# A change to a kernel

A Trainium2 kernel in Tile for eight cores. Each change is traced through the code before it is run; then its result is given, and at the end why.

## The inputs

From the reference program:

~~~python
D_MODEL = 1024
BATCH = 1
SEQ = 1024
DEPTH = 1
HEAD_DIM = 64
H_HGRN = 4
H_GLA = 6
H_RWKV = 6
W_HGRN = H_HGRN * HEAD_DIM
W_GLA = H_GLA * HEAD_DIM
W_RWKV = H_RWKV * HEAD_DIM
MIX_WIDTH = W_HGRN + W_GLA + W_RWKV
GLA_GATE_RANK = 16
GLA_GATE_NORMALIZER = 16.0
RWKV_DECAY_RANK = 64
RWKV_ICLR_RANK = 64
RWKV_GATE_RANK = 128
RWKV_GN_EPS = 64e-5
N_HGRN_COLS = 4 * W_HGRN
N_GLA_COLS = 4 * W_GLA + GLA_GATE_RANK
N_RWKV_COLS = 3 * W_RWKV + RWKV_DECAY_RANK + RWKV_ICLR_RANK + RWKV_GATE_RANK
N_IN = N_HGRN_COLS + N_GLA_COLS + N_RWKV_COLS
RWKV_SPLITS = [W_RWKV, 2 * W_RWKV, 3 * W_RWKV, 3 * W_RWKV + RWKV_DECAY_RANK,
               3 * W_RWKV + RWKV_DECAY_RANK + RWKV_ICLR_RANK]
D_FF = 4 * D_MODEL
CHUNK = 64
LN_EPS = 1e-5
RMS_EPS = 1e-5
F_MIN = 1e-30
DEEPNORM_ALPHA = (2.0 * DEPTH) ** 0.25
DEEPNORM_BETA = (8.0 * DEPTH) ** -0.25
kernel_name = "hybrid_hgrn2_gla_rwkv7_deepnorm_adaln"
_first_inputs = setup_float32
_narrow_inputs = setup_float32
~~~

The reference program's inputs, by name, type and shape, before any split over the cores:

~~~text
x: bfloat16 [1, 1024, 1024]
c: bfloat16 [1, 1024]
hgrn_lb_logits: bfloat16 [1, 256]
ada_w: bfloat16 [1, 1024, 6144]
ada_b: bfloat16 [1, 6144]
w_in: bfloat16 [1, 1024, 3984]
hgrn_norm_g: bfloat16 [1, 256]
gla_alpha_up: bfloat16 [1, 16, 384]
gla_alpha_b: bfloat16 [1, 384]
gla_norm_g: bfloat16 [1, 384]
rwkv_mu: bfloat16 [1, 1408]
rwkv_w0: bfloat16 [1, 384]
rwkv_w_up: bfloat16 [1, 64, 384]
rwkv_a0: bfloat16 [1, 384]
rwkv_a_up: bfloat16 [1, 64, 384]
rwkv_g_up: bfloat16 [1, 128, 384]
rwkv_k_k: bfloat16 [1, 384]
rwkv_k_a: bfloat16 [1, 384]
rwkv_r_k: bfloat16 [1, 6, 64]
rwkv_gn_g: bfloat16 [1, 384]
rwkv_gn_b: bfloat16 [1, 384]
w_out: bfloat16 [1, 1024, 1024]
ln1_g: bfloat16 [1, 1024]
ln1_b: bfloat16 [1, 1024]
mlp_w_up: bfloat16 [1, 1024, 4096]
mlp_w_down: bfloat16 [1, 4096, 1024]
ln2_g: bfloat16 [1, 1024]
ln2_b: bfloat16 [1, 1024]
~~~

## The kernel

This version passes the check below. Parts that the changes do not touch are left out, as marked.

~~~python
import contextlib
import numpy as np
import ml_dtypes
import concourse.bass as bass
from concourse import mybir
from concourse.libnrt import PhysicalAddress, get_dma_mask_from_physical, logical_to_physical_core_id
from concourse.kernels.custom_comms.mesh import tile_mesh_allgather_device
F32 = mybir.dt.float32
BF = mybir.dt.bfloat16
A = mybir.AluOpType
AF = mybir.ActivationFunctionType
AX = mybir.AxisListType
G8 = [list(range(8))]
ALPHA = 2.0 ** 0.25
P = 128
def input_shard_spec():
    return {}
def _level_mask(h):
    s = np.arange(P)[:, None]
    t = np.arange(P)[None, :]
    return ((s // h) % 2 == 0) & ((t // h) % 2 == 1) & (s // (2 * h) == t // (2 * h))
def _diag_mask(g):
    s = np.arange(P)[:, None]
    t = np.arange(P)[None, :]
    return (s // g == t // g) & (s <= t)
def _consts():
    s = np.arange(P)[:, None]
    t = np.arange(P)[None, :]
    first = [np.eye(P), (s // 64 == t // 64)]
    rest = [s <= t, s < t]
    for l in range(7):
        m = _level_mask(1 << l).T.reshape(P, -1, 2, 1 << l)[:, :, 0, :].reshape(P, 64)
        rest.append(m)
    rest += [_diag_mask(16), _level_mask(64), _level_mask(32), _level_mask(16)]
    rest += [_diag_mask(64), _level_mask(64)]
    f = np.concatenate([np.asarray(m, np.float32) for m in first], 1)
    r = np.concatenate([np.asarray(m, np.float32) for m in rest], 1)
    tbl = np.zeros((8, P, 10), np.float32)
    for pid in range(8):
        tbl[pid, :, 0:8] = (np.arange(8) < pid)[None, :]
        tbl[pid, :, 8] = float(pid > 0)
        if pid > 0:
            tbl[pid, pid - 1, 9] = 1.0
    return f.astype(ml_dtypes.bfloat16), r.astype(ml_dtypes.bfloat16), tbl
NSLOT = 9
NMK = 2 * P + 7 * 64 + 6 * P
MH = 2 * P + 7 * 64
MG = MH + 4 * P
LNEXP = "natural_log_exp_and_others"
def kernel(tc, ins, outs):
    nc = tc.nc
    V, S, PE, PL = nc.vector, nc.scalar, nc.tensor, nc.gpsimd
    out = outs[0]
    cf, cr, tblnp = _consts()
    cf_d = nc.inline_tensor(cf, name="cfirst")
    cr_d = nc.inline_tensor(cr, name="crest")
    tbl_d = nc.inline_tensor(tblnp, name="ctbl")
    pid = nc.partition_id()
    st = contextlib.ExitStack()
    cp = st.enter_context(tc.sbuf_pool(name="cp", bufs=1))
    wp = st.enter_context(tc.sbuf_pool(name="wp", bufs=NSLOT))
    ps = st.enter_context(tc.psum_pool(name="ps", bufs=1))
    acc = st.enter_context(tc.psum_pool(name="acc", bufs=1))
    mixs = contextlib.ExitStack()
    mp = mixs.enter_context(tc.sbuf_pool(name="mp", bufs=1))
    def T(pool, shape, dt, name, tag=None, bufs=None):
        kw = {}
        if tag is not None:
            kw["tag"] = tag
        if bufs is not None:
            kw["bufs"] = bufs
        return pool.tile(shape, dt, name=name, **kw)
    def F3(name, shape=None, g=""):
        return T(mp, shape or [P, 3, P], F32, name, "f384" + g, 3)
    def B3(name, shape=None, g=""):
        return T(mp, shape or [P, 3, P], BF, name, "b384" + g, 2)
    def PS(shape, name, dt=F32, g=False):
        return ps.tile(shape, dt, name=name, tag="psg" if g else "psr", bufs=2 if g else 4)
    def after(later, *earlier):
        for e in earlier:
            tc.add_manual_dep(later.ins, e.ins.name, mybir.DependencyInfo(mybir.DependencyClass.NoSync, mybir.DependencyReason.SCHED_ONLY), reason="table order")
    fl = lambda t: t.rearrange("p a b -> p (a b)")
    def dep(later, earlier):
        tc.add_manual_dep(later.ins, earlier.ins.name, mybir.DependencyInfo(mybir.DependencyClass.Sync, mybir.DependencyReason.DATA), reason="dma order")
    def warm_pe(n, src, w=512):
        t = ps.tile([P, 512], F32, name="pwm", tag="psr", bufs=4)
        for _ in range(n):
            PE.matmul(t[:, 0:w], ident, src, start=True, stop=True)
    sync = nc.sync
    wdmas = []
    def wslot(name):
        return wp.tile([P, 4096], BF, name=name, tag="w")
    def wdma(o, i, after=None):
        d = sync.dma_start(out=o, in_=i)
        if len(wdmas) >= 2:
            dep(d, wdmas[-2])
        if after is not None:
            dep(d, after)
        wdmas.append(d)
        return d
    def load_cols(w, c0, n, name, after=None):
        t = wslot(name)
        v = t[:, 0:8 * n].rearrange("p (k n) -> p k n", k=8)
        wdma(v, w[:, c0:c0 + n].rearrange("(k p) n -> p k n", p=P), after)
        return v
    w_in = ins["w_in"][0]
    crow = T(mp, [8, P], BF, "crow")
    cst = T(cp, [P, 2 * P], BF, "cst")
    xt = T(cp, [P, 1024], BF, "xt")
    xlast = T(mp, [8, 1024], BF, "xlast")
    tbl = T(cp, [P, 10], F32, "tbl")
# ... lines 112 to 116 left out
    gup = T(mp, [P, 384], BF, "gup")
    mk = T(mp, [P, NMK], BF, "mk")
    warm = T(cp, [P, 1], F32, "warm")
    lnb = T(cp, [P, 1], F32, "lnb")
    zr = T(cp, [1, 640], BF, "zr")
    V.memset(warm[:], 0.0)
    V.memset(lnb[:], float(10 * np.log(2.0)))
    V.memset(zr[:], 0.0)
    S.activation(warm[:], warm[:], AF.Tanh)
# ... lines 126 to 130 left out
    RB = 2576
# ... lines 132 to 142 left out
    ident = cst[:, 0:P]
# ... lines 144 to 206 left out
    X = T(mp, [P, 6, P], BF, "X")
    XT = T(mp, [P, 6, P], BF, "XT")
# ... lines 209 to 245 left out
    for k in range(8):
        o_, i_ = hT(k)[:, 1:129], px[k % 2][:, k // 2, :]
        if k % 2:
            S.activation(o_, i_, AF.Identity, scale=s1p[:, k:k + 1], bias=sh1[:, k:k + 1])
        else:
            V.tensor_scalar(o_, i_, s1p[:, k:k + 1], sh1[:, k:k + 1], A.mult, A.add)
    def zero_bank(dst):
        n = dst.shape[-1]
        PE.matmul(dst, zr[:, 512:640], zr[:, 0:n], start=True, stop=False, skip_group_check=True)
    oa = [acc.tile([P, 512], F32, name="oa%d" % i) for i in range(2)]
    zero_bank(oa[0][:])
    zero_bank(oa[1][:])
    def oacc(head, lhsT, rhs, w=64):
        c0 = head * 64
        b, o = divmod(c0, 512)
        assert o + w <= 512
        PE.matmul(oa[b][:, o:o + w], lhsT, rhs, start=False, stop=False, skip_group_check=True)
    def zfm(w, c0, n, name, halo):
        nb = n // P
        q = 129 if halo else P
        t = PS([P, 3 if halo else 4, q], name, g=not halo)
        for b in range(nb):
            for k in range(8):
                PE.matmul(t[:, b, :], w[:, k, c0 + b * P:c0 + (b + 1) * P], hT(k)[:, 129 - q:129], start=(k == 0), stop=(k == 7))
        return t
    def ztm(w, c0, n, name):
        t = PS([P, 512], name, g=True)
        for k in range(8):
            PE.matmul(t[:, 0:n], hT(k)[:, 1:129], w[:, k, c0:c0 + n], start=(k == 0), stop=(k == 7))
        return t
    sh = {}
    def shift_mix(z, nb, r0, name, tag):
        t1 = T(mp, [P, 3, P], F32, name + "_t", "smt", 2)
        o = T(mp, [P, nb, P], BF, name, tag)
        for b in range(nb):
            S.activation(t1[:, b, :], z[:, b, 1:129], AF.Copy, scale=omu[:, r0 + b:r0 + b + 1])
        for b in range(nb):
            V.scalar_tensor_tensor(o[:, b, :], z[:, b, 0:128], mu[:, r0 + b:r0 + b + 1], t1[:, b, :], A.mult, A.add)
        return o
    def rwkv():
        zx = zfm(w_hx, 0, 256, "zx", True)
        hx = shift_mix(zx, 2, 9, "hx", "hx")
        S.activation(th[0:64, :], hx[0:64, 0, :], AF.Tanh)
        V.tensor_copy(hax[0:64, :], hx[64:128, 0, :])
# ... lines 290 to 297 left out
        zrr = zfm(w_r, 0, 384, "zrr", True)
        km = shift_mix(zk, 3, 3, "km", "A1")
        kkr = T(mp, [P, 3, P], BF, "kkr", "A2")
        ksq = B3("ksq")
        rm = shift_mix(zrr, 3, 0, "rm", "rm")
        zv = zfm(w_v, 0, 384, "zv", True)
        for b in range(3):
            V.tensor_scalar(kkr[:, b, :], km[:, b, :], prm[:, 11 + b:12 + b], None, A.mult)
        V.tensor_tensor(ksq[:], kkr[:], kkr[:], A.mult)
        pss = PS([P, 3, P], "pss")
        PE.matmul(pss[:], bones, ksq[:], start=True, stop=True)
        tw = F3("tw")
        ta = B3("ta")
        t1_ = S.activation(tw[:], pw[:], AF.Tanh, scale=0.5)
        t2_ = S.activation(sg[:], hx[:, 1, :], AF.Tanh, scale=0.5)
        t3_ = S.activation(ta[:], pa[:], AF.Tanh, scale=0.5)
        pl1 = S.preload_act_table_set(LNEXP)
        after(pl1, t1_, t2_, t3_)
        vm = shift_mix(zv, 3, 6, "vm", "A4")
        sgb = T(mp, [P, P], BF, "sgb")
        PL.tensor_scalar(sgb[:], sg[:], 0.5, 0.5, A.mult, A.add)
        DC = 0.5 * float(np.exp(-0.5))
        lw = F3("lw")
        V.tensor_scalar(lw[:], tw[:], 1.0, -DC, A.add, A.mult)
        kss = F3("kss")
        V.tensor_scalar(kss[:], pss[:], 1e-24, None, A.max)
        bb = T(mp, [P, 3, P], F32, "bb", "B1")
        V.tensor_tensor_scan(fl(bb[:]), fl(rst[:]), fl(lw[:]), 0.0, A.mult, A.add)
        krs = B3("krs")
        ln1_ = S.activation(kss[:], kss[:], AF.Ln, scale=float(2 ** 20))
        after(ln1_, pl1)
        sh["pl1"], sh["ln1"] = pl1, S.activation(krs[:], kss[:], AF.Exp, scale=-0.5, bias=lnb[:])
        dd = T(mp, [P, 3, P], F32, "dd", "B2")
        V.tensor_tensor(dd[:], bb[:], bb[:, :, 63:64].to_broadcast([P, 3, P]), A.subtract)
        ai = T(mp, [P, 3, P], BF, "ai", "A9")
        V.tensor_scalar(ai[:], ta[:], 0.5, 0.5, A.mult, A.add)
# ... lines 334 to 342 left out
        AR = T(mp, [P, 3, 2, P], BF, "AR")
# ... lines 344 to 355 left out
        for h in range(6):
# ... lines 357 to 360 left out
            PE.matmul(pg[:, 256:512], Kh[r:r + 64, b, :], rhs, start=True, stop=True)
            S.copy(Gm[:, h, :].rearrange("p (a b) -> p a b", b=P)[:, 0:4:3, :], pg[:].rearrange("p (a b) -> p a b", b=P)[:, 0:4:3, :])
            V.tensor_tensor(Gm[:, h, 128:384], pg[:, 128:384], mk[:, 0:256], A.mult)
            PL.tensor_tensor(Gm[:, h, 384:512], Gm[:, h, 384:512], mk[:, 0:P], A.mult)
        yield
        D1 = T(mp, [P, 3], F32, "D1")
# ... lines 367 to 376 left out
            PL.tensor_scalar(BKe[:, 0, b, :], Bh[:, b, :], D2[:, b:b + 1], None, A.mult)
            bke = PL.tensor_scalar(BKe[:, 1, b, :], Kh[:, b, :], D2[:, b:b + 1], None, A.mult)
        tb = T(mp, [P, 3, P], BF, "tb")
        after(PL.tensor_tensor(tb[:], rm[:], kn[:], A.mult), bke)
        for b in range(3):
            PL.tensor_scalar(tb[:, b, :], tb[:, b, :], prm[:, 17 + b:18 + b], None, A.mult)
        dP = T(mp, [P, 3, 64], F32, "dP")
        for b in range(3):
            PL.tensor_scalar(dP[:, b, :], idc[:], Pd[:, b:b + 1], None, A.mult)
        ZA = T(mp, [P, 6, P], BF, "ZA")
        vt = T(mp, [P, 6, 64], BF, "vt")
        BKt = T(mp, [P, 2, 384], BF, "BKt")
        def half(t, l, odd):
            return t.rearrange("p a (c two w) -> p a c two w", two=2, w=1 << l)[:, :, :, odd, :]
        def tm_copies():
            pt1 = PS([P, 6, P], "pt1", BF)
            for b in range(3):
                PE.transpose(pt1[:, b, :], ARs[:, b, 0, :], ident)
                PE.transpose(pt1[:, 3 + b, :], vm[:, b, :], ident)
            S.copy(ZA[:, :, 64:128], pt1[:, 0:3, :].rearrange("p a (h k) -> p (a h) k", h=2))
            S.copy(vt[:].rearrange("p h k -> p (h k)"), fl(pt1[:, 3:6, :]))
        def tm_copies2():
            pt2 = PS([P, 6, P], "pt2", BF)
            for b in range(3):
                PE.transpose(pt2[:, b, :], BKe[:, 0, b, :], ident)
                PE.transpose(pt2[:, 3 + b, :], BKe[:, 1, b, :], ident)
            S.copy(BKt[:].rearrange("p a b -> p (a b)"), fl(pt2[:]))
            pz = PS([P, 6, 64], "pz")
            for h in range(6):
                PE.matmul(pz[:, h, :], Gm[:, h, 256:384], vt[:, h, :], start=True, stop=True)
            S.copy(ZA[:, :, 0:64], pz[:])
        for l in range(0, 7):
            h = 1 << l
            cw = lambda t: t.rearrange("p a (c w) -> p a c w", w=h)
            m = mk[:, 2 * P + 64 * l:2 * P + 64 * l + 64].unsqueeze(1).to_broadcast([P, 3, 64])
            for g in range(2):
                hs = slice(3 * g, 3 * g + 3)
# ... lines 414 to 418 left out
                if l < 6:
                    pxx = PS([P, 3, 64], "pxx")
                    for j in range(3):
                        PE.matmul(pxx[:, j, :], ident, half(X[:, hs], l, 0)[:, j], start=True, stop=False)
                        PE.matmul(pxx[:, j, :], XT[:, 3 * g + j, :], ue[:, j], start=False, stop=True)
                pxt = PS([P, 3, 64], "pxt")
                for j in range(3):
                    PE.matmul(pxt[:, j, :], Ut[:, l, 3 * g + j, :], half(XT[:, hs], l, 1)[:, j], start=True, stop=True)
                if l < 6:
                    S.copy(half(X[:, hs], l, 0), cw(pxx[:]))
                xo = half(XT[:, hs], l, 1)
                V.tensor_tensor(xo, xo, cw(pxt[:]), A.add)
# ... lines 431 to 437 left out
        for g in range(2):
            psw = PS([P, 3, P], "psw")
            for j in range(3):
                PE.matmul(psw[:, j, :], XT[:, 3 * g + j, :], ZA[:, 3 * g + j, :], start=True, stop=True)
            V.tensor_copy(Wt[:, 3 * g:3 * g + 3, :], psw[:, :, 64:128])
            S.copy(SA0[:, 3 * g:3 * g + 3, :], psw[:, :, 0:64])
        XR = T(mp, [P, 3, 2, 64], BF, "XR")
        pmm = PS([P, 3, P], "pmm")
# ... lines 446 to 448 left out
        for b in range(3):
            vp = vt[:, 2 * b:2 * b + 2, :].rearrange("p h k -> p (h k)")
            sp = SA0[:, 2 * b:2 * b + 2, :].rearrange("p h k -> p (h k)")
            PE.matmul(puu[:, b, :], BKt[:, 1, b * P:(b + 1) * P], vp, start=True, stop=False)
            PE.matmul(puu[:, b, :], BKt[:, 0, b * P:(b + 1) * P], sp, start=False, stop=True)
        for r in (0, 64):
            V.tensor_tensor(XR[r:r + 64, :, 0, :], pmm[r:r + 64, :, r:r + 64], dP[r:r + 64], A.add)
        for r in (0, 64):
            S.copy(XR[r:r + 64, :, 1, :], puu[r:r + 64, :, r:r + 64])
        XRall = T(mp, [P, 8, 384], BF, "XRall")
        tile_mesh_allgather_device(tc, XRall[:], XR[:].rearrange("p a c b -> p (a c b)"), "R p f -> S p R f", replica_groups=G8, stream="r")
        yield
        pq = PS([P, 3, P], "pq")
        PE.matmul(pq[:], ident, ARs[:, :, 1, :], start=True, stop=False, skip_group_check=True)
        for h in range(6):
            b, r = h // 2, 64 * (h % 2)
            PE.matmul(pq[r:r + 64, b, :], Wt[:, h, :], Gm[:, h, 128:256], start=False, stop=False, skip_group_check=True)
        Qt = T(mp, [P, 3, P], BF, "Qt")
        S.copy(Qt[:], pq[:])
        for h in range(6):
            oacc(10 + h, Gm[:, h, 384:512], vt[:, h, :])
            oacc(10 + h, Gm[:, h, 128:256], SA0[:, h, :])
        yield
        pbn = PS([P, 6], "pbn")
        for b in range(3):
            PE.matmul(pbn[:, 2 * b:2 * b + 2], tb[:, b, :], bones[:, 0:P:64], start=True, stop=True)
        bon = T(mp, [P, 6], F32, "bon")
        V.tensor_copy(bon[:], pbn[:])
        pgt = PS([P, 384], "pgt")
        PE.matmul(pgt[:], sgb[:], gup[:], start=True, stop=True)
        gtt = B3("gtt", [P, 384])
        S.copy(gtt[:], pgt[:])
        gadd = T(mp, [P, 384], BF, "gadd")
        V.tensor_tensor(gadd[:].rearrange("p (h k) -> p h k", h=6), vt[:], bon[:].unsqueeze(2).to_broadcast([P, 6, 64]), A.mult)
        V.tensor_tensor(gadd[:], gadd[:], boff["rwkv_gn_b"], A.add)
        V.tensor_tensor(gadd[:], gadd[:], gtt[:], A.mult)
        V.tensor_tensor(gmr[:, 640:1024], boff["rwkv_gn_g"], gtt[:], A.mult)
        sh["gadd"] = gadd
        yield
        xr = XRall[:].rearrange("p c (a t b) -> p c a t b", a=3, t=2)
        sh["gate"] = V.tensor_copy(Sall[:, 1], xr[:, 0, :, 1, :])
        for c in range(1, 7):
            for r in (0, 64):
                psn = PS([P, 3, 64], "psn")
                PE.matmul(psn[r:r + 64], ident[r:r + 64, r:r + 64], xr[r:r + 64, c, :, 1, :], start=True, stop=False, skip_group_check=True)
                for b in range(3):
                    PE.matmul(psn[r:r + 64, b, :], xr[r:r + 64, c, b, 0, :], Sall[r:r + 64, c, b, :], start=False, stop=False, skip_group_check=True)
                (V.tensor_copy if r == 0 else S.copy)(Sall[r:r + 64, c + 1], psn[r:r + 64])
            yield
        sh["Qt"] = Qt
    def rwkv_fin():
        for r in (0, 64):
            (V.tensor_copy if r == 0 else S.copy)(Sb[r:r + 64, :, r:r + 64], Sall[r:r + 64, bass.ds(pid, 1), :, :].rearrange("p o a b -> p (o a) b"))
        for b in range(3):
            oacc(10 + 2 * b, sh["Qt"][:, b, :], Sb[:, b, :], w=P)
    Sall = T(mp, [P, 8, 3, 64], BF, "Sall")
    PL.memset(Sall[:, 0], 0.0)
    XG = T(mp, [P, 330], BF, "XG")
    bend = T(mp, [P, 5], F32, "bend")
    gmr = T(mp, [P, 1024], BF, "gmr")
    qins = {}
    def logsig(src, n, name):
        au = F3(name + "_a", [P, n, P], "g")
        S.activation(au[:], src, AF.Abs)
        S.activation(au[:], au[:], AF.Exp, scale=-1.0)
        after(S.activation(au[:], au[:], AF.Ln, bias=1.0), sh["pl3"])
        V.scalar_tensor_tensor(fl(au[:]), fl(src), 0.0, fl(au[:]), A.min, A.subtract)
        return au
    def gla(name, n, q, k, lg, ls, vtok, head0, pair0, levels, g, m0):
        A_ = lambda i: ("A%d" % i) if name == "g" else None
        nl = len(levels)
        b = T(mp, [P, n, P], F32, name + "_b", "B1" if name == "g" else "B2")
        V.tensor_tensor_scan(fl(b[:]), fl(rst[:, 0:n, :]), fl(lg[:]), 0.0, A.mult, A.add)
        V.tensor_scalar(bend[:, pair0:pair0 + n], b[:, :, 127], ls, None, A.mult)
        Ei = T(mp, [P, n, 2, P], BF, name + "_Ei")
        for p_ in range(n):
            S.activation(Ei[:, p_, 1, :], b[:, p_, :], AF.Exp, scale=-ls, bias=bend[:, pair0 + p_:pair0 + p_ + 1])
        ke = T(mp, [P, n, P], BF, name + "_ke", A_(4))
        V.tensor_tensor(ke[:], k[:], Ei[:, :, 1, :], A.mult)
        yield
        pk = PS([P, n, P], name + "_pk", BF, g=True)
        for p_ in range(n):
            PE.transpose(pk[:, p_, :], ke[:, p_, :], ident)
        kt = T(mp, [P, n, P], BF, name + "_kt", A_(6))
        S.copy(kt[:], pk[:])
        pu = PS([P, n, P], name + "_pu", g=True)
        for p_ in range(n):
            PE.matmul(pu[:, p_, :], kt[:, p_, :], vtok[:, p_ * P:(p_ + 1) * P], start=True, stop=True)
        xg = XG[:, 0:320].rearrange("p (a v) -> p a v", a=5)
        S.copy(xg[0:64, pair0:pair0 + n, :], pu[0:64, :, 0:64])
        V.tensor_copy(xg[64:128, pair0:pair0 + n, :], pu[64:128, :, 64:128])
        yield
        D = T(mp, [P, nl + 1, n, P], F32, name + "_D", "gD")
        bv = b[:].rearrange("p a (c w) -> p (a c) w", w=g)
        PL.tensor_tensor(D[:, 0].rearrange("p a (c w) -> p (a c) w", w=g), bv, bv[:, :, g // 2 - 1:g // 2].to_broadcast([P, n * P // g, g]), A.subtract)
        V.tensor_scalar(D[:, 0], D[:, 0], 43.0 / ls, -43.0 / ls, A.min, A.max)
        for li, h in enumerate(levels, 1):
            bv = b[:].rearrange("p a (c w) -> p (a c) w", w=2 * h)
            dv = D[:, li].rearrange("p a (c w) -> p (a c) w", w=2 * h)
            rf = bv[:, :, h - 1:h].to_broadcast([P, n * 64 // h, h])
            V.tensor_tensor(dv[:, :, h:2 * h], bv[:, :, h:2 * h], rf, A.subtract)
            PL.tensor_tensor(dv[:, :, 0:h], rf, bv[:, :, 0:h], A.subtract)
        E = T(mp, [P, nl + 2, n, P], BF, name + "_E", "gE")
        S.activation(E[:, 0:nl + 1], D[:], AF.Exp, scale=ls)
        S.activation(E[:, nl + 1], D[:, 0], AF.Exp, scale=-ls)
        yield
        S.activation(Ei[:, :, 0, :], b[:], AF.Exp, scale=ls)
        qin = T(mp, [P, n, P], BF, name + "_qin", A_(5))
        PL.tensor_tensor(qin[:], q[:], Ei[:, :, 0, :], A.mult)
        qins[name] = qin
        qh = T(mp, [P, nl + 1, n, P], BF, name + "_qh")
        kh = T(mp, [P, nl + 1, n, P], BF, name + "_kh")
        f4 = lambda t: t.rearrange("p a b c -> p a (b c)")
        V.tensor_tensor(f4(qh[:]), f4(E[:, 0:nl + 1]), fl(q[:]).unsqueeze(1).to_broadcast([P, nl + 1, n * P]), A.mult)
        PL.tensor_tensor(f4(kh[:]), f4(E[:, 1:nl + 2]), fl(k[:]).unsqueeze(1).to_broadcast([P, nl + 1, n * P]), A.mult)
        yield
        nm_ = nl + 1
        sm = T(mp, [P, n, 2, nm_, P], BF, name + "_sm")
        for p_ in range(n):
            for r in range(2):
                pc = PS([P, nm_, P], name + "_pc", g=True)
                for i in range(nm_):
                    ki = nl if i == 0 else i - 1
                    PE.matmul(pc[:, i, :], kh[64 * r:64 * r + 64, ki, p_, :], qh[64 * r:64 * r + 64, i, p_, :], start=True, stop=True)
                sv = sm[:, p_, r].rearrange("p a b -> p (a b)")
                mv = mk[:, m0:m0 + nm_ * P]
                V.tensor_tensor(sv, pc[:].rearrange("p a b -> p (a b)"), mv, A.mult)
            yield
            if p_ > 0:
                av(p_ - 1, sm, nm_, head0, vtok)
        av(n - 1, sm, nm_, head0, vtok)
        yield
    def av(p_, sm, nm_, head0, vtok):
        for r in range(2):
            hd = 2 * p_ + r
            for i in range(nm_):
                oacc(head0 + hd, sm[:, p_, r, i, :], vtok[:, hd * 64:hd * 64 + 64])
    def silu_gate(t, z, n, normg, dst, name):
        t2 = B3(name + "_t2", [P, n], g="g")
        V.scalar_tensor_tensor(t2[:], t, 1.0, z, A.add, A.mult)
        PL.tensor_scalar(dst, t2[:], 0.5, None, A.mult)
        PL.tensor_tensor(dst, dst, normg, A.mult)
    def glah():
        zg_r = ztm(w_gr, 0, 384, "zg_r")
        pha = PS([16, P], "pha", g=True)
        for k in range(8):
            PE.matmul(pha[:], w_gr[:, k, 384:400], hT(k)[:, 1:129], start=(k == 0), stop=(k == 7))
        hal = T(mp, [17, P], BF, "hal")
        V.memset(hal[:], 1.0)
        S.copy(hal[0:16, :], pha[:])
        yield
        zh_i = ztm(w_hi, 0, 512, "zh_i")
        hv = T(mp, [P, 256], BF, "hv", "A9")
        S.copy(hv[:], zh_i[:, 0:256])
        yield
        pl2 = S.preload_act_table_set("exp_and_others")
        after(pl2, sh["ln1"])
        sgl_t = F3("sgl_t", [P, 384], g="g")
        t1_ = S.activation(sgl_t[:], zg_r[:, 0:384], AF.Tanh, scale=0.5)
# ... lines 608 to 610 left out
        silu_gate(shg_t[:], zh_i[:, 256:512], 256, boff["hgrn_norm_g"], gmr[:, 0:256], "shg")
        zh_q = zfm(w_hq, 0, 512, "zh_q", False)
        tq = F3("tq", [P, 2, P], g="g")
        t3_ = S.activation(tq[:], zh_q[:, 0:2, :], AF.Tanh, scale=0.5)
        pl3 = S.preload_act_table_set(LNEXP)
        for t_ in (t1_, t2_, t3_):
            after(t_, pl2)
            after(pl3, t_)
        sh["pl3"] = pl3
        yield
        hq = T(mp, [P, 2, P], BF, "hq", "A7")
        hq0 = B3("hq0", [P, 2, P], g="g")
        V.scalar_tensor_tensor(fl(hq0[:]), fl(tq[:]), 1.0, fl(zh_q[:, 0:2, :]), A.add, A.mult)
        PL.tensor_scalar(hq[:], hq0[:], 0.5 * 0.125, None, A.mult)
        hlog = logsig(zh_q[:, 2:4, :], 2, "hl")
        hkx = F3("hkx", [P, 2, P], g="g")
        V.tensor_tensor(hkx[:], hlog[:], zh_q[:, 2:4, :], A.subtract)
        hk = T(mp, [P, 2, P], BF, "hk", "A8")
        S.activation(hk[:], hkx[:], AF.Exp)
        V.tensor_scalar(hlog[:], hlog[:], float(np.log(1e-30)), None, A.max)
        yield
        pal = PS([P, 3, P], "pal", g=True)
# ... lines 633 to 635 left out
        yield
        zg_k = zfm(w_gk, 0, 384, "zg_k", False)
        gk = T(mp, [P, 3, P], BF, "gk", "A1")
        S.copy(gk[:], zg_k[:, 0:3, :])
        yield
        zg_v = ztm(w_gv, 0, 384, "zg_v")
        gv = T(mp, [P, 384], BF, "gv", "A3")
        S.copy(gv[:], zg_v[:, 0:384])
        yield
        gq = T(mp, [P, 3, P], BF, "gq", "A2")
        gh = gla("h", 2, hq, hk, hlog, 1.0, hv, 0, 3, [64, 32, 16], 16, MH)
        gg = gla("g", 3, gq, gk, glog, 1.0 / 16.0, gv, 4, 0, [64], 64, MG)
        for g_ in (gh, gg, gh, gg):
            next(g_)
            yield
        V.tensor_copy(XG[:, 320:325], bend[:])
        V.tensor_tensor(XG[:, 325:330], bend[:], XG[:, 320:325], A.subtract)
        XGall = T(mp, [P, 8, 330], BF, "XGall")
        tile_mesh_allgather_device(tc, XGall[:], XG[:], "R p f -> S p R f", replica_groups=G8, stream="g")
        sh["XGall"] = XGall
        yield "sent"
        zg_q = zfm(w_gq, 0, 384, "zg_q", False)
        S.mul(gq[:], zg_q[:, 0:3, :], 0.125)
        yield
        for g_ in (gh, gh, gg, gg):
            next(g_)
            yield
        sh["gh"], sh["gg"] = gh, gg
    def coefs():
        XGall = sh["XGall"]
        cm = tbl[:, 0:8]
        lp = T(mp, [P, 5, 8], F32, "lp")
        V.tensor_tensor(lp[:], XGall[:, :, 320:325].rearrange("p c a -> p a c"), XGall[:, :, 325:330].rearrange("p c a -> p a c"), A.add)
        V.tensor_tensor(lp[:], lp[:], cm.unsqueeze(1).to_broadcast([P, 5, 8]), A.mult)
        rst8 = T(cp, [P, 5, 8], F32, "rst8")
        V.memset(rst8[:], 1.0)
        V.memset(rst8[:, :, 0:1], 0.0)
        ic = T(mp, [P, 5, 8], F32, "ic")
        V.tensor_tensor_scan(fl(ic[:]), fl(rst8[:]), fl(lp[:]), 0.0, A.mult, A.add)
        V.tensor_tensor(ic[:], ic[:, :, 7:8].to_broadcast([P, 5, 8]), ic[:], A.subtract)
        S.activation(ic[:], ic[:], AF.Exp)
        cf_ = T(mp, [P, 5, 8], F32, "cf_")
        V.tensor_tensor(cf_[:], ic[:], cm.unsqueeze(1).to_broadcast([P, 5, 8]), A.mult)
        Wc = T(mp, [P, 5, 7, 64], BF, "Wc", "big")
        for p_ in range(5):
            eng = V if p_ in (0, 1, 2) else PL
            eng.tensor_tensor(Wc[:, p_], XGall[:, 0:7, p_ * 64:p_ * 64 + 64], cf_[:, p_, 0:7].unsqueeze(2).to_broadcast([P, 7, 64]), A.mult)
        yield
        pws = PS([P, 5, 64], "pws")
        for c in range(7):
            PE.matmul(pws[:], ident, Wc[:, :, c, :], start=(c == 0), stop=(c == 6))
        yield
        V.tensor_copy(Sw[0:64, :, 0:64], pws[0:64])
        S.copy(Sw[64:128, :, 64:128], pws[64:128])
        for p_ in range(5):
            src = qins["g"][:, p_, :] if p_ < 3 else qins["h"][:, p_ - 3, :]
            oacc(4 + 2 * p_ if p_ < 3 else 2 * (p_ - 3), src, Sw[:, p_, :], w=P)
    def modrest():
        pm2 = PS([P, 4], "pm2", g=True)
# ... lines 695 to 711 left out
        yield
    def fold(pieces, eng=None):
        for i in pieces:
            k, n = divmod(i, 2)
            (eng or V).tensor_tensor(wo[n][:, k, :], wo[n][:, k, :], gbc1[:, n * 512:(n + 1) * 512], A.mult)
    s2p = T(cp, [P, 8], F32, "s2p")
# ... lines 718 to 721 left out
    def gate_bcast(i, dst):
        for hf in range(2):
            pgb = PS([P, 4, P], "pgb")
            for j in range(4):
                c_ = i * 8 + hf * 4 + j
                PE.matmul(pgb[:, j, :], g1p[:, c_:c_ + 1].to_broadcast([P, P]), ident, start=True, stop=True)
            S.copy(dst[:, hf * 512:(hf + 1) * 512], fl(pgb[:]))
    R, G, M2 = rwkv(), glah(), modrest()
    def step(g, n=1):
        for _ in range(n):
            if next(g, "end") == "end":
                return
    step(R, 16)
    step(G, 7)
    step(M2, 1)
    step(G, 5)
    step(R)
    step(G, 1)
    step(R)
    step(G, 100)
    oT = T(cp, [P, 8, P], BF, "oT")
    og = T(mp, [P, 1024], BF, "og", "xlast")
    osq = T(mp, [P, 16, 64], BF, "osq", "big")
    ssm = T(mp, [P, 16], F32, "ssm")
    var = T(mp, [P, 16], F32, "var")
    rs = T(mp, [P, 16], F32, "rs")
    on = T(mp, [P, 16, 64], BF, "on", "h_qh")
    onf = on[:].rearrange("p h k -> p (h k)")
    mean = T(mp, [P, 6], F32, "mean")
    msq = T(mp, [P, 6], F32, "msq")
    hd = lambda t: t.rearrange("p (h k) -> p h k", k=64)
    oA, oB, oR = hd(oa[0][:]), hd(oa[1][:, 0:128]), hd(oa[1][:, 128:512])
    aI = T(mp, [P, 2, P], BF, "aI")
    AH = 1.1875
    PL.tensor_scalar(aI[:, 0, :], ident, AH, None, A.mult)
    PL.tensor_scalar(aI[:, 1, :], ident, ALPHA - AH, None, A.mult)
    def out_part(k0, k1):
        poT = PS([P, k1 - k0, P], "poT", BF)
        for k in range(k0, k1):
            PE.transpose(poT[:, k - k0, :], og[:, k * P:(k + 1) * P], ident)
        V.tensor_copy(oT[:, k0:k1], poT[:])
        for n in range(2):
            for k in range(k0, k1):
                PE.matmul(po[n][:], oT[:, k, :], wo[n][:, k, :], start=False, stop=(k == 7), skip_group_check=True)
    po = []
    def norm_g():
        po.extend(PS([P, 512], "po", g=True) for n in range(2))
        for n in range(2):
            for i in range(2):
                PE.matmul(po[n][:], aI[:, i, :], xt[:, n * 512:(n + 1) * 512], start=(i == 0), stop=False, skip_group_check=True)
        for sl, src in ((slice(0, 8), oA), (slice(8, 10), oB)):
            S.activation(osq[:, sl], src, AF.Square)
        V.tensor_reduce(ssm[:, 0:10], osq[:, 0:10], AX.X, A.add)
        V.tensor_scalar(var[:, 0:10], ssm[:, 0:10], 1.0 / 64, 1e-5, A.mult, A.add)
        after(S.activation(var[:, 0:10], var[:, 0:10], AF.Ln), sh["pl3"])
        S.activation(rs[:, 0:10], var[:, 0:10], AF.Exp, scale=-0.5)
        yield
        for sl, src in ((slice(0, 8), oA), (slice(8, 10), oB)):
            n = src.shape[1]
            V.tensor_tensor(on[:, sl], src, rs[:, sl].unsqueeze(2).to_broadcast([P, n, 64]), A.mult)
        V.tensor_tensor(og[:, 0:640], onf[:, 0:640], gmr[:, 0:640], A.mult)
        yield
    def norm_r():
        S.activation(osq[:, 10:16], oR, AF.Square)
        V.tensor_reduce(mean[:], oR, AX.X, A.add)
        V.tensor_scalar(mean[:], mean[:], 1.0 / 64, None, A.mult)
        V.tensor_reduce(ssm[:, 10:16], osq[:, 10:16], AX.X, A.add)
        V.tensor_tensor(msq[:], mean[:], mean[:], A.mult)
        V.scalar_tensor_tensor(var[:, 10:16], ssm[:, 10:16], 1.0 / 64, msq[:], A.mult, A.subtract)
        V.tensor_scalar(var[:, 10:16], var[:, 10:16], 0.0, 64e-5, A.max, A.add)
        after(S.activation(var[:, 10:16], var[:, 10:16], AF.Ln), sh["pl3"])
        S.activation(rs[:, 10:16], var[:, 10:16], AF.Exp, scale=-0.5)
        V.tensor_tensor(on[:, 10:16, :], oR, mean[:].unsqueeze(2).to_broadcast([P, 6, 64]), A.subtract)
        V.tensor_tensor(onf[:, 640:1024], onf[:, 640:1024], gmr[:, 640:1024], A.mult)
        V.tensor_tensor(on[:, 10:16, :], on[:, 10:16, :], rs[:, 10:16].unsqueeze(2).to_broadcast([P, 6, 64]), A.mult)
        V.tensor_tensor(og[:, 640:1024], onf[:, 640:1024], sh["gadd"][:], A.add)
    ET = mybir.EngineType
    C, NG = coefs(), norm_g()
    step(sh["gh"], 4)
    with tc.manual_schedule(engines={ET.PE, ET.DVE, ET.Activation, ET.Pool}):
        step(M2, 1)
        step(C)
        step(M2, 1)
        fold(range(0, 8), PL)
        step(R)
        step(C, 1)
        step(sh["gg"])
        step(R)
        step(C, 1)
        step(sh["gg"])
        step(R)
        step(sh["gg"])
        step(R)
        step(sh["gg"])
        fold(range(8, 10))
        step(R)
        step(NG)
        step(R)
        step(NG)
        fold(range(10, 12))
        step(R, 2)
        rwkv_fin()
        out_part(0, 5)
        norm_r()
        fold(range(12, 16))
        out_part(5, 8)
        warm_pe(12, xt[:, 0:512])
    wu = []
    for n in range(8):
        wu.append(load_cols(ins["mlp_w_up"][0], n * 512, 512, "w_u", sh["gate"] if n == 1 else None))
    mixs.close()
    fp = st.enter_context(tc.sbuf_pool(name="fp", bufs=1, reuse_waits="tile"))
    wp2 = st.enter_context(tc.sbuf_pool(name="wp2", bufs=8, reuse_waits="tile"))
    wd = []
    for hf in range(2):
        for n in range(4):
            t = wp2.tile([P, 4096], BF, name="w_d", tag="w2")
            v = t[:].rearrange("p (k n) -> p k n", k=8)
            wdma(v, ins["mlp_w_down"][0, n * 1024:(n + 1) * 1024, hf * 512:(hf + 1) * 512].rearrange("(k p) n -> p k n", p=P))
            wd.append(v)
    lnp = T(fp, [P, 4, 1024], BF, "lnp")
    for i, nm in enumerate(("ln1_g", "ln1_b", "ln2_g", "ln2_b")):
        nc.scalar.dma_start(out=lnp[:, i, :], in_=ins[nm][0:1, :].to_broadcast([P, 1024]))
    eps = T(fp, [P, 1], F32, "eps")
    V.memset(eps[:], 1e-5)
    def ln_scale(stt, name):
        ag = T(fp, [P, 2], F32, name + "_ag")
        V.bn_aggr(ag[:], stt.rearrange("p a b -> p (a b)"))
        r = T(fp, [P, 3], F32, name + "_r")
        after(S.activation(r[:, 0:1], ag[:, 1:2], AF.Ln, bias=eps[:]), sh["pl3"])
        S.activation(r[:, 1:2], r[:, 0:1], AF.Exp, scale=-0.5)
        V.scalar_tensor_tensor(r[:, 2:3], ag[:, 0:1], -1.0, r[:, 1:2], A.mult, A.mult)
        return ag[:, 0:1], r[:, 1:2], r[:, 2:3]
# ... lines 855 to 858 left out
    n1 = [T(fp, [P, 512], BF, "n1%d" % n) for n in range(2)]
    V.tensor_scalar(n1[0][:], po[0][:], mu1, rs1, A.subtract, A.mult)
    S.activation(n1[1][:], po[1][:], AF.Identity, scale=rs1, bias=nb1)
    h2 = [T(fp, [P, 4, P], BF, "h2%d" % n) for n in range(2)]
    for n in range(2):
        pxx1 = PS([P, 4, P], "pxx1", BF)
        for k in range(4):
            PE.transpose(pxx1[:, k, :], n1[n][:, k * P:(k + 1) * P], ident)
        for k in range(4):
            c = 4 * n + k
            if n:
                S.activation(h2[n][:, k, :], pxx1[:, k, :], AF.Identity, scale=hsc[:, c:c + 1], bias=hbi[:, c:c + 1])
            else:
                V.tensor_scalar(h2[n][:, k, :], pxx1[:, k, :], hsc[:, c:c + 1], hbi[:, c:c + 1], A.mult, A.add)
    aT = T(fp, [P, 32, P], BF, "aT")
# ... lines 874 to 876 left out
    for i in range(2):
        PL.memset(fl(oall[i][:]), 0.0)
    for n in range(8):
        pu = PS([P, 4, P], "pup")
# ... lines 881 to 894 left out
    for i, (c0, w) in enumerate(((0, 512), (512, 256), (768, 256))):
        pd = acc.tile([P, 512], F32, name="pd", tag="oa%d" % (i % 2))
# ... lines 897 to 904 left out
    n2 = T(fp, [P, 1024], BF, "n2")
    V.tensor_scalar(n2[:, 0:512], t2[:, 0:512], mu2, rs2, A.subtract, A.mult)
    S.activation(n2[:, 512:1024], t2[:, 512:1024], AF.Identity, scale=rs2, bias=nb2)
    x2 = [T(fp, [P, 512], BF, "x2%d" % i) for i in range(2)]
# ... lines 909 to 936 left out
~~~

## The check

Each version is built for the chip and then run in the instruction-level simulator with its race detector on. The run must end, and the outputs must be finite and agree with the reference within bounds. A version can fail by a data race, a semaphore race, a deadlock, NaN or inf, wrong values, a read of memory that it has not written, or a refusal by the build. The simulator fills memory that was never written with NaN and refuses most reads of bytes that still belong to an earlier tile. Tile gives a tile its slot at its first write; tiles of one tag take their slots in the order in which the code first writes them, while other ready work may be reordered; a deadlock over slots is found when the kernel is built. The race detector takes semaphore waits and drains, with what follows from them, as order. Queue order serves between TensorE's matmuls and transposes, except in the row-tile case below; on another engine it does not order a compute instruction's write after an earlier compute instruction's read, whatever the distance. It also counts as data races, when nothing orders them, two engines on one PSUM bank and 32-partition quadrant, reads included; two matmuls from different row tiles of one tiling mode into one bank and quadrant; and two Pool instructions in which different Q7 cores both read or both write the same 16 partitions, the cores being counted from each operand's start partition. A wait on an engine's compute instruction covers its earlier compute instructions. Most reads of SBUF or PSUM bytes last written under another tensor's name are refused, padding included.

## Change 1, to the kernel above

~~~diff
--- before.py
+++ after.py
@@ -31,8 +31,9 @@
     for l in range(7):
         m = _level_mask(1 << l).T.reshape(P, -1, 2, 1 << l)[:, :, 0, :].reshape(P, 64)
         rest.append(m)
-    rest += [_diag_mask(16), _level_mask(64), _level_mask(32), _level_mask(16)]
-    rest += [_diag_mask(64), _level_mask(64)]
+    for m in (_diag_mask(16), _level_mask(32), _level_mask(16), _diag_mask(64)):
+        rest.append(np.concatenate([m[0:64, 0:64]] * 2, 0))
+    rest.append(np.eye(P) - (s // 64 == t // 64) / 64.0)
     f = np.concatenate([np.asarray(m, np.float32) for m in first], 1)
     r = np.concatenate([np.asarray(m, np.float32) for m in rest], 1)
     tbl = np.zeros((8, P, 10), np.float32)
@@ -43,9 +44,10 @@
             tbl[pid, pid - 1, 9] = 1.0
     return f.astype(ml_dtypes.bfloat16), r.astype(ml_dtypes.bfloat16), tbl
 NSLOT = 9
-NMK = 2 * P + 7 * 64 + 6 * P
 MH = 2 * P + 7 * 64
-MG = MH + 4 * P
+MG = MH + 3 * 64
+MC = MG + 64
+NMK = MC + P
 LNEXP = "natural_log_exp_and_others"
 def kernel(tc, ins, outs):
     nc = tc.nc
@@ -313,7 +315,7 @@
         t3_ = S.activation(ta[:], pa[:], AF.Tanh, scale=0.5)
         pl1 = S.preload_act_table_set(LNEXP)
         after(pl1, t1_, t2_, t3_)
-        vm = shift_mix(zv, 3, 6, "vm", "A4")
+        vm = shift_mix(zv, 3, 6, "vm", "vm")
         sgb = T(mp, [P, P], BF, "sgb")
         PL.tensor_scalar(sgb[:], sg[:], 0.5, 0.5, A.mult, A.add)
         DC = 0.5 * float(np.exp(-0.5))
@@ -389,12 +391,13 @@
         def half(t, l, odd):
             return t.rearrange("p a (c two w) -> p a c two w", two=2, w=1 << l)[:, :, :, odd, :]
         def tm_copies():
-            pt1 = PS([P, 6, P], "pt1", BF)
+            pt1 = PS([P, 3, P], "pt1", BF)
+            pvc = PS([P, 3, P], "pvc")
             for b in range(3):
                 PE.transpose(pt1[:, b, :], ARs[:, b, 0, :], ident)
-                PE.transpose(pt1[:, 3 + b, :], vm[:, b, :], ident)
-            S.copy(ZA[:, :, 64:128], pt1[:, 0:3, :].rearrange("p a (h k) -> p (a h) k", h=2))
-            S.copy(vt[:].rearrange("p h k -> p (h k)"), fl(pt1[:, 3:6, :]))
+                PE.matmul(pvc[:, b, :], vm[:, b, :], mk[:, MC:MC + P], start=True, stop=True)
+            S.copy(ZA[:, :, 64:128], pt1[:].rearrange("p a (h k) -> p (a h) k", h=2))
+            S.copy(vt[:].rearrange("p h k -> p (h k)"), fl(pvc[:]))
         def tm_copies2():
             pt2 = PS([P, 6, P], "pt2", BF)
             for b in range(3):
@@ -479,21 +482,25 @@
         gtt = B3("gtt", [P, 384])
         S.copy(gtt[:], pgt[:])
         gadd = T(mp, [P, 384], BF, "gadd")
-        V.tensor_tensor(gadd[:].rearrange("p (h k) -> p h k", h=6), vt[:], bon[:].unsqueeze(2).to_broadcast([P, 6, 64]), A.mult)
+        pbv = PS([P, 3, P], "pbv", BF)
+        for b in range(3):
+            PE.transpose(pbv[:, b, :], vm[:, b, :], ident)
+        V.tensor_tensor(gadd[:].rearrange("p (h k) -> p h k", h=6), pbv[:].rearrange("p a (h k) -> p (a h) k", h=2), bon[:].unsqueeze(2).to_broadcast([P, 6, 64]), A.mult)
         V.tensor_tensor(gadd[:], gadd[:], boff["rwkv_gn_b"], A.add)
         V.tensor_tensor(gadd[:], gadd[:], gtt[:], A.mult)
         V.tensor_tensor(gmr[:, 640:1024], boff["rwkv_gn_g"], gtt[:], A.mult)
         sh["gadd"] = gadd
         yield
         xr = XRall[:].rearrange("p c (a t b) -> p c a t b", a=3, t=2)
-        sh["gate"] = V.tensor_copy(Sall[:, 1], xr[:, 0, :, 1, :])
+        sh["gate"] = S.copy(Sall[:, 1], xr[:, 0, :, 1, :])
         for c in range(1, 7):
             for r in (0, 64):
                 psn = PS([P, 3, 64], "psn")
                 PE.matmul(psn[r:r + 64], ident[r:r + 64, r:r + 64], xr[r:r + 64, c, :, 1, :], start=True, stop=False, skip_group_check=True)
                 for b in range(3):
                     PE.matmul(psn[r:r + 64, b, :], xr[r:r + 64, c, b, 0, :], Sall[r:r + 64, c, b, :], start=False, stop=False, skip_group_check=True)
-                (V.tensor_copy if r == 0 else S.copy)(Sall[r:r + 64, c + 1], psn[r:r + 64])
+                S.copy(Sall[r:r + 64, c + 1], psn[r:r + 64])
+            warm_pe(2, xt[:, 0:P], P)
             yield
         sh["Qt"] = Qt
     def rwkv_fin():
@@ -562,27 +569,35 @@
         V.tensor_tensor(f4(qh[:]), f4(E[:, 0:nl + 1]), fl(q[:]).unsqueeze(1).to_broadcast([P, nl + 1, n * P]), A.mult)
         PL.tensor_tensor(f4(kh[:]), f4(E[:, 1:nl + 2]), fl(k[:]).unsqueeze(1).to_broadcast([P, nl + 1, n * P]), A.mult)
         yield
-        nm_ = nl + 1
-        sm = T(mp, [P, n, 2, nm_, P], BF, name + "_sm")
+        inner = [(0, nl)] + [(li, li - 1) for li in range(2, nl + 1)]
+        ni = len(inner)
+        sm = T(mp, [P, n, 2, ni + 1, 64], BF, name + "_sm")
+        mv = mk[:, m0:m0 + ni * 64].rearrange("p (i t) -> p i t", i=ni).unsqueeze(1).to_broadcast([P, 2, ni, 64])
         for p_ in range(n):
+            pc = PS([P, 2, ni + 1, 64], name + "_pc", g=True)
             for r in range(2):
-                pc = PS([P, nm_, P], name + "_pc", g=True)
-                for i in range(nm_):
-                    ki = nl if i == 0 else i - 1
-                    PE.matmul(pc[:, i, :], kh[64 * r:64 * r + 64, ki, p_, :], qh[64 * r:64 * r + 64, i, p_, :], start=True, stop=True)
-                sv = sm[:, p_, r].rearrange("p a b -> p (a b)")
-                mv = mk[:, m0:m0 + nm_ * P]
-                V.tensor_tensor(sv, pc[:].rearrange("p a b -> p (a b)"), mv, A.mult)
+                kr, qr = kh[64 * r:64 * r + 64, :, p_, :], qh[64 * r:64 * r + 64, :, p_, :]
+                for i, (qi, ki) in enumerate(inner):
+                    for t0 in (0, 64):
+                        PE.matmul(pc[t0:t0 + 64, r, i, :], kr[:, ki, t0:t0 + 64], qr[:, qi, t0:t0 + 64], start=True, stop=True)
+                PE.matmul(pc[0:64, r, ni, :], kr[:, 0, 0:64], qr[:, 1, 64:128], start=True, stop=True)
+            V.tensor_tensor(sm[:, p_, :, 0:ni, :], pc[:, :, 0:ni, :], mv, A.mult)
+            S.copy(sm[0:64, p_, :, ni, :], pc[0:64, :, ni, :])
             yield
             if p_ > 0:
-                av(p_ - 1, sm, nm_, head0, vtok)
-        av(n - 1, sm, nm_, head0, vtok)
-        yield
-    def av(p_, sm, nm_, head0, vtok):
+                av(p_ - 1, sm, ni, head0, vtok)
+        av(n - 1, sm, ni, head0, vtok)
+        yield
+    def av(p_, sm, ni, head0, vtok):
+        def part(s0, t0, i):
+            PE.matmul(oa[b][t0:t0 + 64, o:o + 64], sm[s0:s0 + 64, p_, r, i, :], vtok[s0:s0 + 64, hd * 64:hd * 64 + 64], start=False, stop=False, skip_group_check=True)
         for r in range(2):
             hd = 2 * p_ + r
-            for i in range(nm_):
-                oacc(head0 + hd, sm[:, p_, r, i, :], vtok[:, hd * 64:hd * 64 + 64])
+            b, o = divmod((head0 + hd) * 64, 512)
+            for i in range(ni):
+                for t0 in (0, 64):
+                    part(t0, t0, i)
+            part(0, 64, ni)
     def silu_gate(t, z, n, normg, dst, name):
         t2 = B3(name + "_t2", [P, n], g="g")
         V.scalar_tensor_tensor(t2[:], t, 1.0, z, A.add, A.mult)
@@ -747,8 +762,6 @@
     rs = T(mp, [P, 16], F32, "rs")
     on = T(mp, [P, 16, 64], BF, "on", "h_qh")
     onf = on[:].rearrange("p h k -> p (h k)")
-    mean = T(mp, [P, 6], F32, "mean")
-    msq = T(mp, [P, 6], F32, "msq")
     hd = lambda t: t.rearrange("p (h k) -> p h k", k=64)
     oA, oB, oR = hd(oa[0][:]), hd(oa[1][:, 0:128]), hd(oa[1][:, 128:512])
     aI = T(mp, [P, 2, P], BF, "aI")
@@ -783,17 +796,13 @@
         yield
     def norm_r():
         S.activation(osq[:, 10:16], oR, AF.Square)
-        V.tensor_reduce(mean[:], oR, AX.X, A.add)
-        V.tensor_scalar(mean[:], mean[:], 1.0 / 64, None, A.mult)
         V.tensor_reduce(ssm[:, 10:16], osq[:, 10:16], AX.X, A.add)
-        V.tensor_tensor(msq[:], mean[:], mean[:], A.mult)
-        V.scalar_tensor_tensor(var[:, 10:16], ssm[:, 10:16], 1.0 / 64, msq[:], A.mult, A.subtract)
-        V.tensor_scalar(var[:, 10:16], var[:, 10:16], 0.0, 64e-5, A.max, A.add)
+        V.tensor_scalar(var[:, 10:16], ssm[:, 10:16], 1.0 / 64, 64e-5, A.mult, A.add)
         after(S.activation(var[:, 10:16], var[:, 10:16], AF.Ln), sh["pl3"])
         S.activation(rs[:, 10:16], var[:, 10:16], AF.Exp, scale=-0.5)
-        V.tensor_tensor(on[:, 10:16, :], oR, mean[:].unsqueeze(2).to_broadcast([P, 6, 64]), A.subtract)
+        fold([15])
+        V.tensor_tensor(on[:, 10:16, :], oR, rs[:, 10:16].unsqueeze(2).to_broadcast([P, 6, 64]), A.mult)
         V.tensor_tensor(onf[:, 640:1024], onf[:, 640:1024], gmr[:, 640:1024], A.mult)
-        V.tensor_tensor(on[:, 10:16, :], on[:, 10:16, :], rs[:, 10:16].unsqueeze(2).to_broadcast([P, 6, 64]), A.mult)
         V.tensor_tensor(og[:, 640:1024], onf[:, 640:1024], sh["gadd"][:], A.add)
     ET = mybir.EngineType
     C, NG = coefs(), norm_g()
@@ -804,26 +813,26 @@
         step(M2, 1)
         fold(range(0, 8), PL)
         step(R)
-        step(C, 1)
+        step(R)
         step(sh["gg"])
         step(R)
-        step(C, 1)
+        step(C)
+        step(sh["gg"])
+        step(R)
+        step(C)
         step(sh["gg"])
         step(R)
         step(sh["gg"])
-        step(R)
-        step(sh["gg"])
+        step(NG)
         fold(range(8, 10))
         step(R)
         step(NG)
+        fold(range(10, 13), PL)
         step(R)
-        step(NG)
-        fold(range(10, 12))
-        step(R, 2)
         rwkv_fin()
+        fold(range(13, 15))
         out_part(0, 5)
         norm_r()
-        fold(range(12, 16))
         out_part(5, 8)
         warm_pe(12, xt[:, 0:512])
     wu = []
~~~

### Trace

1. The hunks, in order.
- `_consts`: six 128-wide masks become four 64-wide ones (`diag16`, `level32`, `level16`, `diag64`, each block stacked twice) plus a centring matrix.
- Constants: `MG`, `MC` and `NMK` change, and so does the width of `mk`.
- `vm`: tag "A4" becomes its own tag "vm".
- `tm_copies`: `pt1` shrinks to 3 blocks. A new PSUM tile `pvc` (tag psr) takes `vm` times the centring matrix, and `vt` is filled from it.
- `gadd`: a new PSUM tile `pbv` (psr, BF) holds transposed `vm` in place of `vt`.
- Scan: `Sall` copies move to ScalarE, and two warm matmuls are added per trip.
- `gla`: one `pc` per `p_` for both `r`, with 64-wide blocks; `sm` is halved.
- `av`: K=64 matmuls into halves of `oa`.
- `norm_r`: the mean is removed and `fold([15])` added.
- Manual schedule: steps of R, C and NG, and the folds, are reordered.

2. Mask indices. `MH` = 256+448 = 704, `MG` = 896, `MC` = 960, `NMK` = 1088. The array holds 2·128 + 7·64 + 4·64 + 128 = 1088 columns, so the count agrees. For h, `levels` = [64,32,16], nl = 3, `inner` = [(0,3),(2,1),(3,2)], ni = 3. Query 0 with key 3 (`E[4]` = exp(-D0)) gets `diag16`. Query 2 with key 1 (`E[2]`) gets `level32`. Query 3 with key 2 gets `level16`. The cross block uses query 1 and key 0, level 64, rows 0:64 against columns 64:128, where the mask is all ones. For g, ni = 1 and `mk[:, 896:960]` is `diag64`. Values agree.

3. Does centring `vt` change the result? Each head's output is linear in v along the value axis, and `pz`, `SA0`, `puu` and the scan carry that axis through unchanged. So centred `vt` gives centred `oR`, and `norm_r` may drop the mean. The bonus term needs plain v, and `pbv` transposes `vm` itself. 1/64 and 63/64 are exact in BF. On the printed uses of `vt`, the values stand.

4. `vm` is now read late, in the `gadd` section. With tag "A4" and one buffer, `g_ke` would have had to wait for that read; with its own tag it need not. Growth is 768 bytes, against 2048 saved in `h_sm`, 1536 in `g_sm` and 768 in `mk`. Space falls.

5. PSUM for `tm_copies`: `pt1` takes 768 bytes and `pvc` 1536, each in its own psr slot of four. The transposes and matmuls interleave but go to different banks. `V.tensor_tensor` in `gadd` has one PSUM input, `pbv`; `bon` is in SBUF. Legal.

6. The `pc` tile. `pc = PS([P, 2, ni + 1, 64], ...)` holds 2·4·64 = 512 fp32 for h, exactly one 2 KiB bank; for g it holds 256 fp32 in one bank. Every operand is 64 partitions by 64 columns, and bank capacity is respected.

Trip p_ = 0, r = 0, i = 0, t0 = 0: `kr` and `qr` start at partition 0, so the matmul uses the row tile at 0 and writes `pc[0:64, 0, 0, :]`, quadrants 0 and 1. With t0 = 64 the row tile is still 0 and quadrants 2 and 3 are written. After i = 2 the cross matmul writes `pc[0:64, 0, 3, :]` from row tile 0.

Trip r = 1, i = 0, t0 = 0: operands are `kh[64:128, ...]` and `qh[64:128, ...]`, row tile 64, and the output is `pc[0:64, 1, 0, :]`. That is the same bank and the same quadrants 0 and 1, at other columns.

7. Is anything placed between row tile 0's writes and row tile 64's writes? The lines are consecutive:
`PE.matmul(pc[0:64, r, ni, :], kr[:, 0, 0:64], qr[:, 1, 64:128], start=True, stop=True)` for r = 0, then the loop's first `PE.matmul(pc[t0:t0 + 64, r, i, :], ...)` for r = 1. Both read `kh` and `qh`, and neither reads a result of the other. No other engine touches `pc` until `V.tensor_tensor(sm[:, p_, :, 0:ni, :], pc...)` after both r. Even a wait by the r = 1 matmul on VectorE or Pool for its operands would say nothing of the r = 0 matmul's completion, since neither engine waits for it.

The Trainium skill's PSUM page says different row tiles may not access one bank at the same time and that software must keep them apart; two such TensorE writes were measured to raise the collision. Queue order does not count across row tiles in the check. Both matmuls have a 64-row, 64-column shape, so the tiling mode is the same. Disjoint columns do not help, because the conflict is by bank and quadrant.

The earlier code made `pc` inside `for r in range(2)`, so each row tile had its own tile and bank. The printed scan does likewise, with a `psn` for each r. The change removes that separation for `pc`.

8. `av` has a second instance. `part(64, 64, i)` reads `sm[64:128]` (row tile 64) and writes `oa[b][64:128]`. Then `part(0, 64, ni)` reads `sm[0:64]` (row tile 0) and writes the same rows and columns of `oa[b]`. This also accumulates into the same elements. Nothing but queue order lies between. For g, with ni = 1, the two are adjacent. Within `part(t0, t0, i)` the two halves go to different quadrants, so that pair is harmless. `sm[64:128, ..., ni, :]` is never written, but `part(0, 64, ni)` reads only rows 0:64, so no unwritten bytes are read.

9. V and S both read `pc`, rows 0:64, after the matmuls. They are two engines on one bank and quadrant, but bank tracking within one tensor serialises them. This closes.

10. Scan and warm-up. `S.copy` reads each `psn`; each r has its own bank. `warm_pe(2, xt[:, 0:P], P)` writes a psr tile that nobody reads, with K = 128; its release follows its own matmuls. No fault.

11. Schedule. C still gets three steps, the last before NG's first. gg still gets four, the fourth emitting `av(2)`, before `po` takes both psg slots. Folds cover 0–7, 8–9, 10–12, 13–14 and 15; pieces 0–9 precede `out_part(0, 5)` and 10–15 precede `out_part(5, 8)`. R gets seven steps in place of eight. The scan needs six yields plus one step to set `sh["Qt"]`, which fits if the section starts at the scan; how many yields precede it lies partly in left-out lines, so this stays open.

12. Ranking. The `pc` conflict of step 7 occurs for the first h pair, on every schedule, and before the later part of the kernel; the `av` conflict of step 8 follows. No printed line gives the build a reason to refuse. The open step count of R is the only rival. The forecast is a data race: two matmuls from row tiles 0 and 64 in one PSUM bank and quadrant.

Verdict before the run: it fails with a data race (chance of passing: 5 in 100).

### Result

The version failed with a data race.

~~~text
concourse.bass_interp.WorkerRaceCondition: Worker process crashed during simulation: 1 (exit code 1), 2 (exit code 1), 3 (exit code 1), 4 (exit code 1), 5 (exit code 1), 6 (exit code 1), 7 (exit code 1), 8 (exit code 1)
Worker 1 raised bass_rust.PsumBankConflict: PSUM bank conflict (core 0): PE WRITE(h_pc_1215) and the earlier PE WRITE(h_pc_1215) both use PSUM bank 5, partitions 0-31, and nothing orders them: the earlier instruction is PE instruction #994 and engine PE is only synchronized with PE instructions through #962. PSUM collision: two Tensor Engine matmuls from different row tiles (stationary operands at SBUF partitions 0 and 64, tiling mode 64x64) write the same PSUM bank quadrant (partitions 0-63 and 0-63) without ordering. The PE array runs different row tiles of one tiling mode concurrently; on t [cut]
Prior Instruction I-1222 :  PE Matmult out=[dt.float32@h_pc_1215_set+192:[[512, 64], [1, 64]]] in=[dt.bfloat16@h_qh_1185_set+320:[[1024, 64], [1, 64]], dt.bfloat16@h_kh_1186_set:[[1024, 64], [1, 64]]] start_tensor_calc=True stop_tensor_calc=True tile_size=(64, 64) tile_position=(0, 0) ldweights=False  layer=timed_kernel
Current Instruction I-1223 :  PE Matmult out=[dt.float32@h_pc_1215_set+256:[[512, 64], [1, 64]]] in=[dt.bfloat16@h_qh_1185_set+65536:[[1024, 64], [1, 64]], dt.bfloat16@h_kh_1186_set+66304:[[1024, 64], [1, 64]]] start_tensor_calc=True stop_tensor_calc=True tile_size=(64, 64) tile_position=(64, 0) ldweights=False  layer=timed_kernel
Prior Instruction Traceback:
File "kernel.py", line 809, in kernel
step(sh["gh"], 4)
File "kernel.py", line 747, in step
if next(g, "end") == "end":
File "kernel.py", line 583, in gla
PE.matmul(pc[0:64, r, ni, :], kr[:, 0, 0:64], qr[:, 1, 64:128], start=True, stop=True)
Current In
~~~

## Trying a fix

Step 7 found it: I-1222 (+192, row tile 0) and I-1223 (+256, row tile 64) write h_pc_1215 in bank 5 unordered. Step 8's pair in `oa` is the same slip. A repair needs one `pc` per `r`, and the cross block inside a 128-row matmul.

~~~diff
--- before.py
+++ after.py
@@ -573,15 +573,16 @@
         ni = len(inner)
         sm = T(mp, [P, n, 2, ni + 1, 64], BF, name + "_sm")
-        mv = mk[:, m0:m0 + ni * 64].rearrange("p (i t) -> p i t", i=ni).unsqueeze(1).to_broadcast([P, 2, ni, 64])
+        mv = mk[:, m0:m0 + ni * 64].rearrange("p (i t) -> p i t", i=ni)
         for p_ in range(n):
-            pc = PS([P, 2, ni + 1, 64], name + "_pc", g=True)
             for r in range(2):
+                pc = PS([P, ni + 1, 64], name + "_pc", g=True)
                 kr, qr = kh[64 * r:64 * r + 64, :, p_, :], qh[64 * r:64 * r + 64, :, p_, :]
                 for i, (qi, ki) in enumerate(inner):
                     for t0 in (0, 64):
-                        PE.matmul(pc[t0:t0 + 64, r, i, :], kr[:, ki, t0:t0 + 64], qr[:, qi, t0:t0 + 64], start=True, stop=True)
-                PE.matmul(pc[0:64, r, ni, :], kr[:, 0, 0:64], qr[:, 1, 64:128], start=True, stop=True)
-            V.tensor_tensor(sm[:, p_, :, 0:ni, :], pc[:, :, 0:ni, :], mv, A.mult)
-            S.copy(sm[0:64, p_, :, ni, :], pc[0:64, :, ni, :])
+                        PE.matmul(pc[t0:t0 + 64, i + t0 // 64, :], kr[:, ki, t0:t0 + 64], qr[:, qi, t0:t0 + 64], start=True, stop=True)
+                PE.matmul(pc[0:64, ni, :], kr[:, 0, 0:64], qr[:, 1, 64:128], start=True, stop=True)
+                V.tensor_tensor(sm[0:64, p_, r, 0:ni, :], pc[0:64, 0:ni, :], mv[0:64], A.mult)
+                V.tensor_tensor(sm[64:128, p_, r, 1:ni + 1, :], pc[64:128, 1:ni + 1, :], mv[64:128], A.mult)
+                S.copy(sm[0:64, p_, r, ni, :], pc[0:64, ni, :])
             yield
             if p_ > 0:
@@ -590,13 +591,14 @@
         yield
     def av(p_, sm, ni, head0, vtok):
-        def part(s0, t0, i):
-            PE.matmul(oa[b][t0:t0 + 64, o:o + 64], sm[s0:s0 + 64, p_, r, i, :], vtok[s0:s0 + 64, hd * 64:hd * 64 + 64], start=False, stop=False, skip_group_check=True)
+        def part(s0, s1, t0, i):
+            PE.matmul(oa[b][t0:t0 + 64, o:o + 64], sm[s0:s1, p_, r, i, :], vtok[s0:s1, hd * 64:hd * 64 + 64], start=False, stop=False, skip_group_check=True)
         for r in range(2):
             hd = 2 * p_ + r
             b, o = divmod((head0 + hd) * 64, 512)
             for i in range(ni):
-                for t0 in (0, 64):
-                    part(t0, t0, i)
-            part(0, 64, ni)
+                part(0, 64, 0, i)
+                if i > 0:
+                    part(64, 128, 64, i)
+            part(0, 128, 64, ni)
     def silu_gate(t, z, n, normg, dst, name):
         t2 = B3(name + "_t2", [P, n], g="g")
~~~

Each `pc` now sees one row tile. In `oa`, row tile 0 of the 64x64 mode writes only rows 0:64 and row tile 64 only rows 64:128; the cross block rides with the last lower block at K=128, another mode. Slot 0's lower half is neither written nor read. The risks are a conflict reported between modes, slot waits on psg, or wrong values hidden so far. The build already got past R's step count, so passing is likelier. Chance of passing: 77 in 100.

The patched version passed the check.

The pass confirms that separate `pc` tiles and the 128-row matmul in `av` satisfy the detector, with values within bounds; neither hunk was tested alone, and the patched version was not run on a chip. The patch is one repair and not the only one, as the word "needs" in the try suggests: a semaphore wait on the earlier row tile's matmul before the later one's would order them as well. The patch puts no wait between the row tiles; it takes them off one bank and quadrant. It gives up the merged `pc`, so each `p_` now uses both psg slots: each `p_` now takes four VectorE multiplies and two ScalarE copies in place of one each. No further printed place needs mending.

## Why change 1 failed

The deciding rule stands in the check and on the skill's PSUM page: different row tiles of one tiling mode may not write one bank and quadrant at once, and queue order does not separate them. The earlier kernel made `pc` inside the `r` loop, and its `av` contracted all 128 rows. A chip is exposed too: that page records error 1004 for such writes at four or more fp32 columns, and here there are 64.

The trace in hindsight. Step 7 decided the case and holds. Step 8's second place, in `av`, was not reached by the failing run. The patched version does not have it: in rows 64:128 of `oa`, the 64-row writes come only from row tile 64, and the cross block goes through a 128-row matmul. Step 11 left open whether seven steps of R suffice, because `rwkv` is partly left out. The patched version leaves that schedule as it was, so its pass speaks for the count, and likewise for the centred `vt` of step 3 and the `vm` tag of step 4.

To carry over. When a change merges per-half PSUM tiles into one, or splits a 128-row matmul into 64-row ones, list for each bank and quadrant the tiling mode and the start partition of every matmul's operands, and treat two row tiles of one mode as unordered, even when their columns are disjoint, unless a wait or an explicit drain orders the later matmul after the earlier one.
